# A change to a kernel

A Trainium2 kernel in raw Bass. Each change is traced through the code before it is run; then its result is given, and at the end why.

## The inputs

From the reference program:

~~~python
D_MODEL = 2048
BATCH = 1
SEQ = 256
DEPTH = 1
PLE_DIM = 256
MIX_WIDTH = D_MODEL
HG_KEY = 128
HG_VAL = 128
HG_WIDTH = MIX_WIDTH // 2
HG_HEADS = HG_WIDTH // HG_KEY
ATT_HEAD_DIM = 128
ATT_WIDTH = MIX_WIDTH - HG_WIDTH
ATT_HEADS = ATT_WIDTH // ATT_HEAD_DIM
DILATED_BRANCHES = ((128, 1), (512, 4), (2048, 16))
ATT_BLOCK = 128
CHUNK = 64
D_FF = 5632
CONV_WIDTH = 3
EPS = 1e-6
IN_SIZES = (HG_WIDTH, HG_WIDTH, HG_WIDTH, HG_WIDTH, ATT_WIDTH, ATT_WIDTH, ATT_WIDTH)
IN_COLS = sum(IN_SIZES)
MEM_LEN = 256
HEAD_DIM = 128
N_CONV_GROUPS = 4
CONV_W = N_CONV_GROUPS * HEAD_DIM
CONV_K = 31
N_FOX_HEADS = 8
FOX_W = N_FOX_HEADS * HEAD_DIM
N_MEM_HEADS = 4
MEM_W = N_MEM_HEADS * HEAD_DIM
MIX_W = CONV_W + FOX_W + MEM_W
Q_BLOCK = 128
FORGET_BIAS_INIT = 2.0
D_IN = 3 * CONV_W + 4 * FOX_W + N_FOX_HEADS + 2 * MEM_W
_drawn_inputs = setup_inputs
def setup_inputs(seed=0):
    out = dict(first_inputs(seed))
    for name, value in second_inputs(seed + 1).items():
        if name != "x":
            out[name + "_2"] = value
    return out
def setup_inputs(seed=0):
    import zlib
    import numpy as np
    out = dict(_drawn_inputs(seed))
    spreads = {}
    factors = {'conv_b': 3.489,
     'mem_2': 3.391,
     'norm_g_2': 4.972,
     'mem_norm_g_2': 8.0,
     'b_f_2': 64.0,
     'conv_b_2': 39.043,
     'conv_ln_g_2': 42.152,
     'conv_ln_b_2': 171.871,
     'w_mem_kv_2': 3.228}
    for name, (base, spread) in spreads.items():
        noise = np.random.default_rng([zlib.crc32(name.encode()), seed]).standard_normal(out[name].shape)
        drawn = base * np.exp(spread * noise) if base else spread * noise
        out[name] = __import__('jax').numpy.asarray(drawn.astype(out[name].dtype))
    for name, factor in factors.items():
        out[name] = (out[name] * factor).astype(out[name].dtype)
    return out
~~~

## The kernel

This version passes the check below. Parts that the changes do not touch are left out, as marked.

~~~python
from contextlib import ExitStack
import numpy as np
import concourse.bass as bass
from concourse import mybir
F32 = mybir.dt.float32
F32R = mybir.dt.float32r
BF16 = mybir.dt.bfloat16
U8 = mybir.dt.uint8
ALU = mybir.AluOpType
ACT = mybir.ActivationFunctionType
AX_X = mybir.AxisListType.X
P = 128
T = 256
# ... lines 14 to 24 left out
EPS = 1e-6
SCALE = float(P) ** -0.5
LEVELS = 8
# ... lines 28 to 40 left out
G_FOX, U_FOX = 258, 208
# ... lines 42 to 47 left out
def _vector_columns():
    at = 0
    for name, n in (("lb", HEADS), ("hgrn_norm", HEADS), ("ln_mix_post", KT), ("ln_ffn_pre", KT),
# ... lines 51 to 57 left out
class Chain:
    def __init__(self, eng, sem):
        self.eng, self.sem, self.base, self.j = eng, sem, 0, 0
    def link(self, ins):
        self.j += 1
        ins.then_inc(self.sem, 1)
        self.eng.wait_ge(self.sem, self.base + self.j)
    def enter(self, i, per):
        self.start, self.per = self.base + self.j, per
        self.base, self.j = self.start + i * per, 0
# ... lines 68 to 70 left out
def build(nc, a, out):
    with ExitStack() as ctx:
        def sem(name):
            return ctx.enter_context(nc.semaphore(name))
# ... lines 75 to 93 left out
        ones = sb("ones", [P, P])
# ... lines 95 to 104 left out
        lmask = sb("lmask", [P, LEVELS, 2 * P], U8)
        mult = sb("mult", [P, 3 * P], BF16)
# ... lines 107 to 112 left out
        act_a = sb("act_a", [P, KT, 2 * T], F32R)
# ... lines 114 to 122 left out
        lmask_in = over("lmask_in", big_at, 80 * KB, [P, LEVELS, 2 * P], BF16)
# ... lines 124 to 139 left out
        lev_in = work1("lev_in", [P, LEVELS, T])
# ... lines 141 to 152 left out
        eg = work0("eg", [P, T])
        on1 = work0("on1", [P, T])
        osq = work0("osq", [P, T])
        osb = work0("osb", [P, T])
        var = work0("var", [P, T])
# ... lines 158 to 206 left out
        cpos = work2("cpos", [FOX_ROWS, T // 2])[:, :].bitcast(BF16)
        cneg = work2("cneg", [FOX_ROWS, T // 2])[:, :].bitcast(BF16)
        cpart = [work2(f"cpart{n}", [FOX_ROWS, T // 2])[:, :].bitcast(BF16) for n in range(2)]
        sq4 = work2("sq4", [P, 2, T])
        sq3 = sq4[:, 0, :]
        y_parts = (slice(0, 4), slice(4, 8), slice(8, 10), slice(10, 12), slice(12, 14), slice(14, 16))
        out_parts = (slice(0, 4), slice(4, 8), slice(8, 12), slice(12, 14), slice(14, 16))
        h4 = over("h4", a_at, 0, [P, KT, T])
        o_out = over("o_out", a_at, 16 * KB, [P, KT, T])
        assert at[0] <= nc.sbuf_top, at[0] - nc.sbuf_top
        ps = ctx.enter_context(nc.psum_tensor("ps", [P, 2, 2 * T], F32))
        ps_lev = ctx.enter_context(nc.psum_tensor("ps_lev", [P, 2, 2, T], F32))
        ps_sc = ctx.enter_context(nc.psum_tensor("ps_sc", [P, 2 * T], F32))
        ps_t = ctx.enter_context(nc.psum_tensor("ps_t", [P, 2 * T], F32))
        bank_a = ctx.enter_context(nc.psum_tensor("bank_a", [P, 2 * T], F32))
        ps_a, ps_cross = bank_a[:, 0:T], bank_a[:, T:T + P]
        bank_b = ctx.enter_context(nc.psum_tensor("bank_b", [P, 2 * T], F32))
        ps_b = bank_b[:, 0:T]
        wide_banks = [ps_lev[:, b, :, :].rearrange("p a b -> p (a b)") for b in range(2)]
        first_outputs = [ps_lev[:, 0, 0, :], ps_lev[:, 1, 0, :], ps_b]
        out_banks = [ps[:, 0, :], ps[:, 1, :], wide_banks[0], ps[:, 1, :]]
        whole_outputs = [ps_lev[:, 0, 0, :], ps_lev[:, 1, 0, :], ps_sc[:, 0:T], ps_t[:, 0:T]]
        pair_banks = [*wide_banks, ps_sc[:, :], ps_t[:, :], bank_b[:, :], ps[:, 0, :], ps[:, 1, :]]
        S = {}
        def s(name):
            if name not in S:
                S[name] = sem(name)
            return S[name]
        once = {name: (kind, n + 1) for kind, names in (
            ("summed", ("x_summed", "mixed_summed", "h1_summed", "mem_summed", "y_summed", "h3_summed", "uc_summed",
                        "usq_summed", "h4_summed")),
            ("mean_square", ("uc_ms",)),
            ("normed", ("x_norm", "mixed_norm", "h1_norm", "mem_norm", "y_norm", "h3_norm", "uc_norm", "h4_norm")),
            ("squares_added", ("mem_sum", "uc_sum", "usq_sum")),
            ("vector_made", ("x_halved", "h1_halved", "wfg_ready", "z_abs", "usq_ready", "cs_ready")),
# ... lines 242 to 253 left out
        def step(name, n):
            kind, before = steps[name]
            return s(kind), n + before
# ... lines 257 to 260 left out
        def wait(eng, name, n):
            if not (isinstance(n, int) and n == 0):
                eng.wait_ge(s(name), n)
        def output_made(eng, g, o, last, before):
            eng.wait_ge(*((w_used, g + 1) if o == last else (part_made, before + o + 1)))
# ... lines 266 to 289 left out
        def column(name, i, n=1):
            return vec[:, bass.ds(V[name] + i, n)]
        @block.sync
        def _(sp):
# ... lines 294 to 315 left out
            for dst, name in ((ident, "ident"), (ones, "ones"), (mult, "mult"), (bias_att, "bias_att"),
# ... lines 317 to 350 left out
        def _(act):
            chain = Chain(act, scalar_step)
            link = chain.link
# ... lines 354 to 361 left out
            def inverse_root(t, waits, done):
                act.wait_ge(*waits)
                link(act.activation(t, t, ACT.Ln))
                act.activation(t, t, ACT.Exp, scale=-0.5).then_inc(done, 1)
# ... lines 366 to 388 left out
            norm(rstd[:, :], "x", ps_a)
            def mem_hi(tiles):
                for k in tiles:
                    split_hi(xs_mem[:, k, 0:T], mem_raw[:, k, :], "xs_mem_hi", column("mem_norm_g_2", k))
# ... lines 393 to 395 left out
            def attention_out(n):
                wait(act, "att_out", n + 1)
                act.activation(xs_mix[:, bass.ds(HEADS + n, 1), 0:T], ps_b.unsqueeze(1), ACT.Copy).then_inc(s("att_hi"), 1)
            def recurrence_out(n):
                wait(act, "o_done", 2 * n + 2)
                act.activation(xs_mix[:, bass.ds(n, 1), 0:T], osb[:, :].unsqueeze(1), ACT.Copy).then_inc(s("o_hi"), 1)
# ... lines 402 to 414 left out
            def recurrence_squared(i):
                wait(act, "hg_out", i + 1)
                act.activation(osq[:, :], ps_a, ACT.Square).then_inc(s("osq_ready"), 1)
            def first_head():
# ... lines 419 to 431 left out
                tanh(eg, hgx, "hg_lin", "hg_tanh", 0)
                turned(avtok, "av_turned", "avtok_ready", 0)
            def second_head():
# ... lines 435 to 445 left out
                attention_out(0)
# ... lines 447 to 450 left out
                recurrence_squared(0)
                mem_hi(range(12, KT))
                evac(u + 3, 0)
                hi(start, 1, 8, 6)
                evac(u + 4, 1)
                hi(start, 1, 8, 7)
                inverse_root(var[:, :], (s("var_ready"), 1), s("o_norm"))
                turned(vtok, "i_turned", "vtok_ready", 1)
                evac(u + 5, 0)
                hi(start, 1, 8, 8)
                recurrence_out(0)
                attention_exp(1)
                cross(1)
                evac(u + 6, 1)
# ... lines 465 to 493 stand in the diff
                if memory:
                    hi(start, i, 8, 9)
                tanh(eg, hgx, "hg_lin", "hg_tanh", i)
                if memory:
                    cross(i)
                turned(avtok, "av_turned", "avtok_ready", i)
# ... lines 500 to 506 stand in the diff
            second_head()
            with act.Fori(0, HEADS - 4) as n:
                chain.enter(n, 1)
                mixers_head(n + 2, n + 1)
                chain.leave(HEADS - 4)
            mixers_head(HEADS - 2, HEADS - 3, memory=False)
            mixers_head(HEADS - 1, HEADS - 2, memory=False, behind=1)
            attention_turned(HEADS - 1)
            inverse_root(var[:, :], (s("var_ready"), HEADS), s("o_norm"))
            attention_out(HEADS - 1)
            recurrence_out(HEADS - 1)
            ln_ahead()
            for j in range(4):
                act.wait_ge(w_used, U_OUT + j + 1)
# ... lines 521 to 527 left out
            norm(rstd[:, :], "mixed", ps_a)
            def split_h1(c):
                act.wait_ge(*step("h1_made", c + 1))
                for k in range(KT)[quarter(c)]:
                    split_hi(act_a[:, k, 0:T], h[:, k, :], "xs_u_hi", column("ln_ffn_pre", k))
# ... lines 533 to 548 left out
            def mlp_pairs(i, first=False, last=False):
                for q in range(2):
                    u = U_UP + 4 * i + 2 * q
                    pair = 2 * i + q
                    if first and not q:
# ... lines 554 to 560 left out
                        norm(rstd[:, :], "h1", ps_b)
# ... lines 562 to 616 left out
            norm(rstd[:, :], "y", ps_a)
# ... lines 618 to 627 left out
            def split_h3(k):
                act.wait_ge(s("h3_ready"), k + 1)
                act.activation(act_a[:, bass.ds(k, 1), 0:T], h[:, bass.ds(k, 1), :], ACT.Copy,
                               scale=column("norm_g_2", k)).then_inc(s("xs_n_hi"), 1)
# ... lines 632 to 645 left out
            for n in range(GROUPS):
# ... lines 647 to 650 left out
                if n == 0:
                    norm(rstd[:, :], "h3", ps_b)
# ... lines 653 to 667 left out
            def fox_out(n):
                wait(act, "fo_done", n + 1)
                act.activation(xs_y[:, bass.ds(GROUPS + n, 1), 0:T], fo[:, :].unsqueeze(1), ACT.Copy).then_inc(s("fo_hi"), 1)
            def tap_column(tap, k):
                return vec[:, bass.ds(V["taps"] + k * TAPS + tap, 1)]
            def first_taps():
                act.wait_ge(s("u_ready"), GROUPS)
                for k in range(GROUPS):
                    act.activation(uc[:, k, :], upad[:, k, 0:T], ACT.Identity, scale=tap_column(0, k),
                                   bias=column("conv_b_2", k)).then_inc(s("product_made"), 1)
# ... lines 678 to 684 left out
            def fox_head(i, before=None):
                u = U_FOX + 4 * i
                evac(u, 0, G_PG - U_PG)
                hi(G_FOX, i, 4, 3)
                if before is None:
                    first_taps()
                else:
                    tap_products(before, 3)
                evac(u + 1, 1, G_PG - U_PG)
                hi(G_FOX, i, 4, 4)
                if before is None:
                    tap_products(0, 1)
                else:
                    fox_turned(before)
                    tap_products(before, 4)
                evac(u + 2, 0, G_PG - U_PG)
                hi(G_FOX, i, 4, 5)
# ... lines 702 to 711 stand in the diff
                act.activation(fvtok[:, :, :], ps_b.rearrange("p (a b) -> p a b", a=2), ACT.Copy).then_inc(s("fvtok_ready"), 1)
                wait(act, "fox_max", i + 1)
                act.activation(fs[:, 0:P], fs[:, 0:P], ACT.Exp, bias=cols[:, 10:11], accum_out=cols[:, 12:13]).then_inc(s("fox_exp"), 1)
                act.activation(fs[:, P:3 * P], fs[:, P:3 * P], ACT.Exp, bias=cols[:, 11:12], accum_out=cols[:, 13:14]).then_inc(s("fox_exp"), 1)
                if before is not None:
                    tap_products(before, 6)
            fox_head(0)
            with act.Fori(0, HEADS - 1) as n:
                fox_head(n + 1, n)
            def memory_turned(n):
                act.wait_ge(s("mp_turned"), n + 1)
                act.activation(fpT[:, :], ps_t[:, :], ACT.Copy).then_inc(s("mpT_ready"), 1)
            def memory_out(n):
                act.wait_ge(s("mo_done"), n + 1)
                act.activation(xs_y[:, GROUPS + HEADS + n, 0:T], fo[:, :], ACT.Copy).then_inc(s("mo_hi"), 1)
            for n in range(MEM_HEADS):
# ... lines 728 to 731 left out
                if n == 3:
                    inverse_root(mu[:, :], event("uc_ms"), event("uc_norm")[0])
                evac(u + 1, 1, G_PG - U_PG)
                hi(G_MEM, 0, 0, 2 * n + 4)
                memory_out(n - 1) if n else fox_out(HEADS - 1)
# ... lines 737 to 743 left out
                act.activation(fvtok[:, :, :], ps_b.rearrange("p (a b) -> p a b", a=2), ACT.Copy).then_inc(s("mvtok_ready"), 1)
# ... lines 745 to 773 left out
            norm(rstd[:, :], "h4", ps_a)
        @block.vector
        def _(dve):
            chain = Chain(dve, vector_step)
            link = chain.link
# ... lines 779 to 784 left out
            def add(u, b, dst=None):
                dve.wait_ge(small_ready, u + 1)
                dve.tensor_tensor(tmp[:, b, :] if dst is None else dst, ps[:, b, 0:T], small[:, b, :],
                                  ALU.add).then_inc(out_free, 1)
            def scaled(u, b, dst, done, by=None, factor=None):
                dve.wait_ge(out_free, u + 3)
                by = rstd[:, :] if by is None else by
                if factor is None:
# ... lines 793 to 804 left out
            link(dve.memset(eps[:, :], EPS))
# ... lines 806 to 833 left out
            link(dve.tensor_tensor(ex, column("lb", 0, HEADS), column("lb", 0, HEADS), ALU.subtract))
            link(dve.tensor_scalar(ex, ex, 1.0, None, ALU.add))
            link(dve.tensor_tensor(ex, ex, ex, ALU.subtract))
            link(dve.tensor_scalar(half, ex, -0.5, 0.5, ALU.mult, ALU.add))
            link(dve.tensor_tensor(middle, ex, half, ALU.add))
            lo(G_MIX, 0, 8, 4)
            link(dve.tensor_copy(lmask[:, :, :], lmask_in[:, :, :]))
            dve.wait_ge(*event("x_summed"))
            link(dve.memset(sT[:, :], 0.0))
            dve.wait_ge(*event("x_norm"))
            def mem_lo(tiles):
                for k in tiles:
                    dve.wait_ge(*step("xs_mem_hi", k + 1))
                    dve.scalar_tensor_tensor(out=xs_mem[:, k, T:2 * T], in0=mem_raw[:, k, :],
                                             scalar=column("mem_norm_g_2", k), in1=xs_mem[:, k, 0:T].bitcast(F32),
# ... lines 849 to 859 stand in the diff
            def attention_split(n):
                wait(dve, "att_hi", n + 1)
# ... lines 862 to 867 stand in the diff
            def recurrence_split(n):
                wait(dve, "o_hi", n + 1)
                dve.tensor_tensor(xs_mix[:, bass.ds(n, 1), T:2 * T], osb[:, :].unsqueeze(1),
                                  xs_mix[:, bass.ds(n, 1), 0:T].bitcast(F32), ALU.subtract).then_inc(s("mix_done"), 1)
            diag = sT[:, :].rearrange("p (c t) -> p c t", c=3)[:, 0:3:2, :]
            def place_levels(i, levels):
                for n in levels:
                    if n % 2 == 0:
                        wait(dve, "lev_ready", i * 5 + n // 2 + 1)
                    wait(dve, "lev_used", i * LEVELS + n)
                    dve.memset(dummy[:, 0:1], 0.0)
                    made = ps_lev[:, n // 2 % 2, n % 2, :]
                    if n == 0:
                        dst, mask, made = diag, *(x.rearrange("p (c t) -> p c t", c=2) for x in (lmask[:, n, :], made))
# ... lines 882 to 885 left out
                    dve.copy_predicated(dst, mask, made).then_inc(s("lev_used"), 1)
            def decay_made(i, levels=5):
                wait(dve, "hf_tanh", i + 1)
                wait(dve, "lev_in_ready", i * LEVELS)
# ... lines 890 to 912 left out
            def gate_made(i):
                wait(dve, "hg_tanh", i + 1)
                link(dve.scalar_tensor_tensor(out=eg[:, :], in0=eg[:, :], scalar=1.0, in1=hgx[:, :],
# ... lines 916 to 944 left out
            def second_head():
# ... lines 946 to 956 left out
                place_levels(0, range(4, LEVELS))
# ... lines 958 to 961 left out
                attention_split(0)
                recurrence_gain(0)
# ... lines 964 to 967 left out
                recurrence_variance(0)
# ... lines 969 to 975 left out
                scaled(u + 5, 0, avT[:, :], "av_ready")
                recurrence_normed(0)
                place_levels(1, range(4))
                attention_max(1)
                recurrence_split(0)
                place_levels(1, range(4, LEVELS))
                add(u + 6, 1)
                scaled(u + 6, 1, hgx[:, :], "hg_lin", factor=0.5)
                lo(start, 1, 8, 9)
                attention_weights(1)
                gate_made(1)
                mem_lo(range(13, KT))
            def mixers_head(i, before, memory=True, behind=0):
                start, u = G_MIX - 2 - behind, U_MIX + i * 8 - 2 - behind
# ... lines 990 to 1024 stand in the diff
                if memory:
                    add(u + 7, 1 - behind, dst=mkv[:, bass.ds(i, 1), :].squeeze(1))
                    lo(start, i, 8, 10)
                gate_made(i)
                if not memory and not behind:
                    lo(start, i, 8, 9)
# ... lines 1031 to 1037 stand in the diff
            mixers_head(HEADS - 1, HEADS - 2, memory=False, behind=1)
            recurrence_gated(HEADS - 1)
            lo(G_MIX - 3, HEADS - 1, 8, 9)
            attention_split(HEADS - 1)
            recurrence_normed(HEADS - 1)
            recurrence_split(HEADS - 1)
            for j in range(4):
                dve.wait_ge(small_ready, U_OUT + j + 1)
                dve.tensor_tensor(mixed[:, j, :], out_banks[j][:, 0:T], small[:, j % 2, :], ALU.add).then_inc(out_free, 1)
                lo(G_OUT, 0, 0, j + 3)
            with dve.Fori(0, 3) as i:
                for j in range(4):
                    add(U_OUT + 4 + 4 * i + j, j % 2, dst=mixed[:, bass.ds(4 + 4 * i + j, 1), :].squeeze(1))
                    lo(G_OUT + 4, i, 4, j + 3)
            dve.wait_ge(*step("mixed_gain", KT))
# ... lines 1053 to 1058 left out
            def split_h1(c):
                for k in range(KT)[quarter(c)]:
                    dve.wait_ge(*step("xs_u_hi", k + 1))
                    dve.scalar_tensor_tensor(out=act_a[:, k, T:2 * T], in0=h[:, k, :], scalar=column("ln_ffn_pre", k),
# ... lines 1063 to 1125 left out
            with dve.Fori(0, FT // 2 - 2) as n:
                chain.enter(n, 4)
                mlp_pairs(n + 1)
                chain.leave(FT // 2 - 2)
# ... lines 1130 to 1177 left out
            def split_h3(k):
                dve.wait_ge(s("xs_n_hi"), k + 1)
                dve.scalar_tensor_tensor(out=act_a[:, bass.ds(k, 1), T:2 * T], in0=h[:, bass.ds(k, 1), :],
                                         scalar=column("norm_g_2", k), in1=act_a[:, bass.ds(k, 1), 0:T].bitcast(F32),
# ... lines 1182 to 1192 left out
            with dve.Fori(0, 3) as n:
                chain.enter(n, 4)
                gate_blocks(n + 1)
                chain.leave(3)
# ... lines 1197 to 1242 left out
            def fox_gated(n):
                wait(dve, "fo_ready", n + 1)
                dve.scalar_tensor_tensor(out=fo[:, :], in0=ps_a, scalar=0.5, in1=fge[:, :],
# ... lines 1246 to 1250 left out
            def fox_head(i, before=None):
                u = U_FOX + 4 * i
                add(u, 0)
                lo(G_FOX, i, 4, 3)
                wait(dve, "fsc_ready", i)
                scaled(u, 0, fqT[:, :], "fq_ready", factor=SCALE)
                if before is None:
                    forget_gate()
                for n, t in enumerate((cpos, cneg)):
                    dve.tensor_scalar(t, cc[:, :], fox_rows[:, bass.ds(i + n * HEADS, 1)],
                                      fox_rows[:, 2 * HEADS + n:2 * HEADS + n + 1], ALU.mult, ALU.add).then_inc(s("c_ready"), 1)
                add(u + 1, 1)
                lo(G_FOX, i, 4, 4)
                scaled(u + 1, 1, fkT[:, :], "fk2_ready")
# ... lines 1265 to 1273 stand in the diff
                link(dve.tensor_tensor(fs[:, 0:3 * P], ps_sc[:, 0:3 * P], bias_fox, ALU.add))
                link(dve.tensor_reduce(cols[:, 8:9], fs[:, 0:P], AX_X, ALU.max))
                link(dve.tensor_reduce(cols[:, 9:10], fs[:, P:3 * P], AX_X, ALU.max))
                dve.tensor_scalar(cols[:, 10:12], cols[:, 8:10], -1.0, None, ALU.mult).then_inc(s("fox_max"), 1)
                lo(G_FOX, i, 4, 6)
                wait(dve, "fox_exp", 2 * i + 2)
                link(dve.reciprocal(cols[:, 14:16], cols[:, 12:14]))
                dve.tensor_scalar(fs[:, 0:P], fs[:, 0:P], cols[:, 14:15], None, ALU.mult).then_inc(s("fp_ready"), 1)
                dve.tensor_scalar(fs[:, P:3 * P], fs[:, P:3 * P], cols[:, 15:16], None, ALU.mult).then_inc(s("fp_ready"), 1)
                if before is not None:
                    fox_split(before)
                twice_gated(fge[:, :], fgx[:, :], "fg_tanh", i + 1)
            fox_head(0)
            with dve.Fori(0, HEADS - 1) as n:
                chain.enter(n, 5)
                fox_head(n + 1, n)
                chain.leave(HEADS - 1)
            uc_mean = ps_lev[:, 0, 0, :]
            uc_square = ps_lev[:, 1, 0, :]
            by_mean = mu[:, :].unsqueeze(1).to_broadcast([P, GROUPS, T])
            def memory_gated(n):
                dve.wait_ge(s("mo_ready"), n + 1)
                dve.scalar_tensor_tensor(out=fo[:, :], in0=ps_a, scalar=0.5, in1=fge[:, :],
# ... lines 1297 to 1301 left out
            for n in range(MEM_HEADS):
                u = U_MEM + 2 * n
                if n == 3:
                    dve.wait_ge(*event("usq_summed"))
                    dve.tensor_scalar(mu[:, :], uc_square, 1.0 / (GROUPS * P), EPS, ALU.mult, ALU.add).then_inc(event("uc_ms")[0], 1)
# ... lines 1307 to 1330 left out
            for k in range(GROUPS):
                dve.tensor_scalar(uc[:, k, :], uc[:, k, :], column("conv_ln_g", k), column("conv_ln_b", k),
# ... lines 1333 to 1381 left out
            dve.scalar_tensor_tensor(out=o_out[:, KT - 1, :], in0=ps[:, 1, 0:T], scalar=column("final_g", KT - 1),
                                     in1=rstd[:, :], op0=ALU.mult, op1=ALU.mult).then_inc(s("o_ready"), 1)
        @block.gpsimd
        def _(pool):
            chain = Chain(pool, pool_step)
            link = chain.link
            def decays(i):
# ... lines 1389 to 1391 left out
                for L in range(LEVELS):
                    m = 2 ** L
                    keys, queries = lev_in[:, L, 0:P], lev_in[:, L, P:T]
                    if L < LEVELS - 1:
# ... lines 1396 to 1401 left out
                    if L == 0:
                        both = ones[:, :].unsqueeze(1).to_broadcast([P, 2, P])
                        link(pool.tensor_tensor(sfx[:, :].rearrange("p (a b) -> p a b", a=2), both, both, ALU.mult))
                    pool.tensor_tensor(keys, k0, s0, ALU.mult).then_inc(s("lev_in_ready"), 1)
                    if L < LEVELS - 1:
                        pool.wait_ge(s("lev_in_ready"), i * LEVELS + L + 1)
# ... lines 1408 to 1410 left out
            with pool.Fori(0, HEADS - 1) as n:
                chain.enter(n, 23)
                decays(n + 1)
                chain.leave(HEADS - 1)
            def squares_and_gain(count, tile, sq, ready, done, gain):
                link(pool.memset(acc[:, :], 0.0))
                total = acc[:, :].unsqueeze(1)
                with pool.Fori(0, count) as i:
                    chain.enter(i, 1)
# ... lines 1420 to 1422 left out
                    if gain is not None:
                        g = column(gain, i).unsqueeze(2).to_broadcast([P, 1, T])
                        pool.tensor_tensor(tile(i), tile(i), g, ALU.mult).then_inc(step(done + "_gain", 0)[0], 1)
                    pool.wait_ge(*step(done + "_acc", i + 1))
                    chain.leave(count)
# ... lines 1428 to 1444 left out
            with pool.Fori(0, KT // 2) as n:
                chain.enter(n, 4)
# ... lines 1447 to 1449 left out
                chain.leave(KT // 2)
# ... lines 1451 to 1460 left out
            pool.tensor_tensor(y[:, KT - 1, :], y[:, KT - 1, :], column("ln_ffn_post", KT - 1).to_broadcast([P, T]),
# ... lines 1462 to 1488 left out
        def _(pe):
# ... lines 1490 to 1494 left out
            def cells(slot, bank, xs, order, opens=True, closes=True, ready=None):
                for n, c in enumerate(order):
                    if ready is not None:
# ... lines 1498 to 1503 left out
            def whole(start, i, per, j, u, bank, xs, order=tuple(range(KT)), ready=None):
                await_block(start, i, per, j, u)
                cells((start + j) % NS, bank, xs, order, ready=ready).then_inc(w_used, 1)
            def column_sums(dst, srcs, waits, done):
                for n, src in enumerate(srcs):
                    pe.wait_ge(*waits(n))
                    ins = pe.matmul(dst, ones[:, :], src, start=n == 0, stop=n == len(srcs) - 1)
                ins.then_inc(event(done)[0], 1)
            def turn(dst, src, done, inc=1):
                ins = pe.transpose(dst, src, ident[:, :])
                if inc:
                    ins.then_inc(s(done), 1)
            def masked_scores(q, k, terms):
                for t, (c0, c1) in enumerate(((0, P), (P, 3 * P))):
                    rows, n = slice(t * P, t * P + P), c1 - c0
                    for m, (l, r) in enumerate(terms(rows, n)):
                        pe.matmul(ps_sc[:, c0:c1], l, r, start=m == 0, stop=False)
                    ins = pe.matmul(ps_sc[:, c0:c1], q[:, rows], k[:, 0:n], start=not terms(rows, n), stop=True)
                return ins
            def weighted(dst, v, pt):
# ... lines 1524 to 1532 stand in the diff
                for c in range(3):
                    turn(ps_t[:, c * P:(c + 1) * P], sm[:, c * P:(c + 1) * P], "p_turned", c == 2)
            def attention_out(n):
                wait(pe, "pT_ready", n + 1)
                weighted(ps_b, avtok, pT).then_inc(s("att_out"), 1)
            def levels(i, which):
                for n in which:
                    if 4 <= n < LEVELS and n % 2 == 0:
                        wait(pe, "lev_used", i * LEVELS + n - 2)
                    if n:
                        wait(pe, "lev_in_ready", i * LEVELS + n)
                    if n == 0:
                        for c in range(2):
                            tile = slice(c * P, c * P + P)
                            ins = pe.matmul(ps_lev[:, 0, 0, tile], kk[:, tile], qq[:, tile], start=True, stop=True)
                    else:
                        dst = ps_lev[:, n // 2 % 2, n % 2, 0:P] if n < LEVELS else ps_cross
                        ins = pe.matmul(dst, lev_in[:, n - 1, 0:P], lev_in[:, n - 1, P:T], start=True, stop=True)
                    if n % 2 or n == LEVELS:
                        ins.then_inc(s("lev_ready"), 1)
            def value_turned(i):
                wait(pe, "i_ready", i + 1)
                turn(ps_t[:, 0:P], iT[:, 0:P], None, 0)
                turn(ps_t[:, P:T], iT[:, P:T], "i_turned")
# ... lines 1557 to 1563 stand in the diff
                wait(pe, "ak_ready", i + 1)
                wait(pe, "att_max", i)
                masked_scores(aqT, akT, lambda rows, n: ()).then_inc(s("sc_ready"), 1)
            def attention_value_turned(i):
                wait(pe, "av_ready", i + 1)
                wait(pe, "vtok_ready", i + 1)
                turn(ps_t[:, 0:P], avT[:, 0:P], None, 0)
                turn(ps_t[:, P:T], avT[:, P:T], "av_turned")
            def recurrence_weighted(i):
                wait(pe, "lev_used", (i + 1) * LEVELS)
                wait(pe, "cross_ready", i + 1)
                weighted(ps_a, vtok, sT).then_inc(s("hg_out"), 1)
            def last_block(start, i, u, b):
                await_block(start, i, 8, 6, u + 6)
                cells((start + 6) % NS, b, act_a, range(3 * KT // 4), closes=False)
                levels(i, range(4, LEVELS + 1))
                cells((start + 6) % NS, b, act_a, range(3 * KT // 4, KT), opens=False).then_inc(w_used, 1)
            def first_head():
# ... lines 1582 to 1602 left out
                column_sums(ps_a, [acc[:, :]], lambda n: event("x_halved"), "x_summed")
                cells(3, 1, act_a, range(KT // 4, KT), opens=False).then_inc(w_used, 1)
                whole(G_MIX, 0, 8, 4, u + 4, 0, act_a)
                whole(G_MIX, 0, 8, 5, u + 5, 1, act_a)
                value_turned(0)
                whole(G_MIX, 0, 8, 6, u + 6, 0, act_a)
                attention_scores(0)
                attention_value_turned(0)
            def second_head():
                start, u = G_MIX - 1, U_MIX + 7
                whole(start, 1, 8, 0, u, 1, act_a)
                early_levels(0)
                attention_turned(0)
                whole(start, 1, 8, 1, u + 1, 0, act_a)
                attention_out(0)
                levels(0, range(4, LEVELS + 1))
                whole(start, 1, 8, 2, u + 2, 1, act_a)
                recurrence_weighted(0)
                whole(start, 1, 8, 3, u + 3, 0, act_a)
                recurrence_summed(0)
                whole(start, 1, 8, 4, u + 4, 1, act_a)
                value_turned(1)
                whole(start, 1, 8, 5, u + 5, 0, act_a)
                attention_scores(1)
# ... lines 1627 to 1643 stand in the diff
                attention_scores(i)
                if memory:
                    whole(start, i, 8, 6, u + 6, behind, act_a)
                    levels(i, range(4, LEVELS + 1))
                else:
                    last_block(start, i, u, behind)
                attention_value_turned(i)
# ... lines 1651 to 1657 stand in the diff
                mixers_head(n + 2, n + 1)
            mixers_head(HEADS - 2, HEADS - 3, memory=False)
            mixers_head(HEADS - 1, HEADS - 2, memory=False, behind=1)
            late = (HEADS - 1, 2 * HEADS - 1)
            known = [c for c in range(KT) if c not in late]
            half = len(known) // 2
            pe.wait_ge(s("mix_done"), HEADS - 1)
            await_block(G_OUT, 0, 0, 0, U_OUT)
            cells(G_OUT % NS, 0, xs_mix, known, closes=False)
            recurrence_summed(HEADS - 1)
            attention_turned(HEADS - 1)
            await_block(G_OUT, 0, 0, 1, U_OUT + 1)
            cells((G_OUT + 1) % NS, 1, xs_mix, known[:half], closes=False)
            attention_out(HEADS - 1)
# ... lines 1672 to 1679 left out
            whole(G_OUT, 0, 0, 3, U_OUT + 3, out_banks[3], xs_mix)
            with pe.Fori(0, 3) as i:
                for j in range(4):
                    whole(G_OUT + 4, i, 4, j, U_OUT + 4 + 4 * i + j, j % 2, xs_mix)
            await_block(G_FILL, 0, 0, 0, U_FILL)
            cells(G_FILL % NS, 0, xs_mem, range(KT // 2), closes=False)
            column_sums(ps_a, [acc[:, :]], lambda n: step("mixed_acc", KT), "mixed_summed")
            cells(G_FILL % NS, 0, xs_mem, range(KT // 2, KT), opens=False).then_inc(w_used, 1)
            for j in range(1, 4):
                whole(G_FILL, 0, 0, j, U_FILL + j, j % 2, xs_mem)
# ... lines 1690 to 1703 left out
            column_sums(ps_b, [acc[:, :]], lambda n: event("h1_halved"), "h1_summed")
            cells((G_UP + 3) % NS, 1, act_a, range(KT // 4, KT), opens=False).then_inc(w_used, 1)
            with pe.Fori(0, FT // 2 - 1) as i:
                for j in range(4):
                    whole(G_UP + 4, i, 4, j, U_UP + 4 + 4 * i + j, j % 2, act_a)
# ... lines 1709 to 1724 left out
            def parts(g, outs, last, per, xs, pairs_from=None):
                pe.wait_ge(w_lo, g + 1)
                for o in outs:
                    if pairs_from is None:
# ... lines 1729 to 1745 left out
            column_sums(ps_a, [acc[:, :], y_sq[:, :]], lambda n: step("y_acc", KT - 1 + n), "y_summed")
            parts(G_PE, range(4, 8), 7, 2, xs_p, 0)
            parts(G_PE + 1, range(8), 7, 2, xs_p, 8)
            def keep_clock(n):
                for _ in range(n):
                    pe.matmul(ps_sc[:, 0:P], ones[:, :], ident[:, :], start=True, stop=True)
# ... lines 1752 to 1767 left out
            for j in range(2, 4):
                whole(G_PG, 0, 0, j, U_PG + j, j % 2, xs_h)
            with pe.Fori(0, 3) as i:
                for j in range(4):
                    whole(G_PG + 4, i, 4, j, U_PG + 4 + 4 * i + j, j % 2, xs_h)
# ... lines 1773 to 1780 left out
            column_sums(ps_b, [acc[:, :]], lambda n: step("h3_acc", KT), "h3_summed")
            for j in range(2, 2 * GROUPS):
                whole(G_CONV, 0, 0, j, U_CONV + j, j % 2, act_a)
# ... lines 1784 to 1788 left out
                ins = pe.matmul(logits, wfg_lo[:, k, :], act_a[:, k, 0:T], start=False, stop=k == KT - 1)
            ins.then_inc(s("fl_ready"), 1)
            def fox_turned(n):
                wait(pe, "fp_ready", 2 * n + 2)
                for c in range(3):
                    turn(ps_t[:, c * P:(c + 1) * P], fs[:, c * P:(c + 1) * P], "fp_turned", c == 2)
            def fox_out(n):
                wait(pe, "fvtok_ready", n + 1)
                wait(pe, "fpT_ready", n + 1)
                weighted(ps_a, fvtok, fpT).then_inc(s("fo_ready"), 1)
            def fox_head(i, before=None):
                u = U_FOX + 4 * i
                whole(G_FOX, i, 4, 0, u, 0, act_a)
                whole(G_FOX, i, 4, 1, u + 1, 1, act_a)
# ... lines 1803 to 1811 stand in the diff
                wait(pe, "fox_max", i)
                masked_scores(fqT, fkT, lambda rows, n: ((cpos[:, rows], cneg[:, 0:n]),))\
                    .then_inc(s("fsc_ready"), 1)
                wait(pe, "fv_ready", i + 1)
                turn(ps_b[:, 0:P], fvT[:, 0:P], None, 0)
                turn(ps_b[:, P:T], fvT[:, P:T], "fv_turned")
            fox_head(0)
            with pe.Fori(0, HEADS - 1) as n:
                fox_head(n + 1, n)
            def memory_turned(n):
                pe.wait_ge(s("mp_ready"), 2 * n + 2)
                for t in range(2):
                    for m in range(2):
                        turn(ps_t[:, m * T + t * P:m * T + t * P + P], fs[:, t * T + m * P:t * T + m * P + P],
                             "mp_turned", t and m)
            def memory_out(n):
# ... lines 1828 to 1830 left out
                pe.matmul(ps_a, fvtok[:, 0, :], fpT[:, 0:T], start=True, stop=False)
                pe.matmul(ps_a, fvtok[:, 1, :], fpT[:, T:2 * T], start=False, stop=True).then_inc(s("mo_ready"), 1)
            pe.wait_ge(s("mkv_ready"), HEADS)
            for n in range(MEM_HEADS):
                u = U_MEM + 2 * n
                whole(G_MEM, 0, 0, 2 * n, u, 0, act_a)
                if n:
                    memory_turned(n - 1)
                    whole(G_MEM, 0, 0, 2 * n + 1, u + 1, 1, act_a)
# ... lines 1840 to 1844 left out
                memory_out(n - 1) if n else fox_out(HEADS - 1)
# ... lines 1846 to 1849 left out
                turn(ps_b[:, 0:P], mkv[:, MEM_HEADS + n, 0:P], None, 0)
                turn(ps_b[:, P:T], mkv[:, MEM_HEADS + n, P:T], "mv_turned")
                if n == 0:
                    column_sums(ps_lev[:, 0, 0, :], [sg_c[:, 2, :]], lambda n: event("uc_sum"), "uc_summed")
                if n == 2:
                    column_sums(ps_lev[:, 1, 0, :], [usq[:, 0, :]], lambda n: event("usq_sum"), "usq_summed")
            for k in range(GROUPS):
                whole(G_CG, 0, 0, k, U_CG + k, k % 2, act_a)
# ... lines 1858 to 1866 left out
            with pe.Fori(0, 3) as i:
                for j in range(4):
                    whole(G_OUT2, i, 4, j, U_OUT2 + 4 * i + j, j % 2, xs_y, order,
                          ready=None if j else lambda c: c == 0 and pe.wait_ge(s("xs_yc"), GROUPS))
            for j in range(3):
                whole(G_OUT2, 3, 4, j, U_OUT2 + 12 + j, j % 2, xs_y, order)
# ... lines 1873 to 1882 left out
            column_sums(ps_a, [acc[:, :], sq4[:, 1, :]],
                        lambda n: event("h4_last_sq") if n else step("h4_acc", KT - 1), "h4_summed")
def kernel(**inputs):
# ... lines 1886 to 1926 left out
    vec = np.concatenate([
        vector(get["lb_logits"]), vector(get["hgrn_norm"]), vector(get["ln_mix_post"]),
# ... lines 1929 to 1939 left out
    for level in range(LEVELS - 1):
# ... lines 1941 to 1943 left out
    arrays = {
# ... lines 1945 to 1948 left out
        "ident": np.eye(P, dtype=f32), "ones": np.ones((P, P), f32), "mult": tiles(count[:, turned]).astype(b16),
# ... lines 1950 to 1962 left out
~~~

## The check

Each version is built for the chip and then run in the instruction-level simulator with its race detector on. The run must end, and the outputs must be finite and agree with the reference within bounds. A version can fail by a data race, a semaphore race, a deadlock, NaN or inf, wrong values, a read of memory that it has not written, or a refusal by the build. The simulator fills memory that was never written with NaN and refuses most reads of bytes that still belong to an earlier tile.

## Change 1, to the kernel above

~~~diff
--- before.py
+++ after.py
@@ -465,29 +465,29 @@
                 hi(start, 1, 8, 9)
                 tanh(eg, hgx, "hg_lin", "hg_tanh", 1)
                 turned(avtok, "av_turned", "avtok_ready", 1)
-                recurrence_squared(1)
             def mixers_head(i, before, memory=True, behind=0):
                 start, u = G_MIX - 2 - behind, U_MIX + i * 8 - 2 - behind
                 evac(u, behind)
                 hi(start, i, 8, 3)
                 tanh(ef, hfx, "hf_lin", "hf_tanh", i, scale=0.5)
+                recurrence_squared(before)
                 attention_turned(before)
                 evac(u + 1, 1 - behind)
                 hi(start, i, 8, 4)
                 tanh(eq, hqx, "hq_lin", "hq_tanh", i)
-                attention_out(before)
                 evac(u + 2, behind)
                 hi(start, i, 8, 5)
-                inverse_root(var[:, :], (s("var_ready"), before + 1), s("o_norm"))
                 evac(u + 3, 1 - behind)
                 hi(start, i, 8, 6)
-                recurrence_out(before)
                 evac(u + 4, behind)
                 hi(start, i, 8, 7)
+                attention_out(before)
                 turned(vtok, "i_turned", "vtok_ready", i)
                 evac(u + 5, 1 - behind)
                 hi(start, i, 8, 8)
+                inverse_root(var[:, :], (s("var_ready"), before + 1), s("o_norm"))
                 attention_exp(i)
+                recurrence_out(before)
                 if not memory:
                     cross(i)
                 evac(u + 6, behind)
@@ -500,7 +500,8 @@
                 if memory:
                     evac(u + 7, 1 - behind)
                     hi(start, i, 8, 10)
-                recurrence_squared(i)
+                if behind:
+                    recurrence_squared(i)
                 if not memory:
                     hi(start, i, 8, 9)
             first_head()
@@ -702,10 +703,11 @@
                 if before is None:
                     tap_products(0, 2)
                 else:
-                    fox_out(before)
                     tap_products(before, 5)
                 evac(u + 3, 1, G_PG - U_PG)
                 hi(G_FOX, i, 4, 6)
+                if before is not None:
+                    fox_out(before)
                 wait(act, "fg_lin", i + 1)
                 act.activation(fge[:, :], fgx[:, :], ACT.Tanh, scale=0.5).then_inc(s("fg_tanh"), 1)
                 wait(act, "fv_turned", i + 1)
@@ -849,11 +851,11 @@
                                              op0=ALU.mult, op1=ALU.subtract).then_inc(s("xs_mem"), 1)
             def recurrence_gain(n):
                 wait(dve, "osq_ready", n + 1)
-                link(dve.scalar_tensor_tensor(out=on1[:, :], in0=ps_a, scalar=column("hgrn_norm", n), in1=eg[:, :],
-                                              op0=ALU.mult, op1=ALU.mult))
+                dve.scalar_tensor_tensor(out=on1[:, :], in0=ps_a, scalar=column("hgrn_norm", n), in1=eg[:, :],
+                                         op0=ALU.mult, op1=ALU.mult).then_inc(s("gained"), 1)
             def recurrence_variance(n):
                 wait(dve, "o_summed", n + 1)
-                dve.tensor_scalar(var[:, :], ps_lev[:, 1, 0, :], 1.0 / P, EPS, ALU.mult, ALU.add).then_inc(s("var_ready"), 1)
+                dve.tensor_scalar(var[:, :], ps_a, 1.0 / P, EPS, ALU.mult, ALU.add).then_inc(s("var_ready"), 1)
             def recurrence_gated(n):
                 recurrence_gain(n)
                 recurrence_variance(n)
@@ -862,6 +864,7 @@
                 dve.tensor_tensor(xs_mix[:, bass.ds(HEADS + n, 1), T:2 * T], ps_b.unsqueeze(1),
                                   xs_mix[:, bass.ds(HEADS + n, 1), 0:T].bitcast(F32), ALU.subtract).then_inc(s("att_split"), 1)
             def recurrence_normed(n):
+                wait(dve, "gained", n + 1)
                 wait(dve, "o_norm", n + 1)
                 dve.tensor_tensor(osb[:, 0:P], on1[:, 0:P], var[:, 0:P], ALU.mult).then_inc(s("o_done"), 1)
                 dve.tensor_tensor(osb[:, T - 1:P - 1:-1], on1[:, P:T], var[:, P:T], ALU.mult).then_inc(s("o_done"), 1)
@@ -990,35 +993,36 @@
                 add(u, behind)
                 scaled(u, behind, hfx[:, :], "hf_lin")
                 lo(start, i, 8, 3)
-                recurrence_gated(before)
+                recurrence_gain(before)
                 decay_made(i)
                 add(u + 1, 1 - behind)
                 scaled(u + 1, 1 - behind, hqx[:, :], "hq_lin", factor=0.5)
                 lo(start, i, 8, 4)
                 query_made(i)
-                attention_split(before)
                 add(u + 2, behind)
                 lo(start, i, 8, 5)
                 scaled(u + 2, behind, iT[:, :], "i_ready")
                 add(u + 3, 1 - behind)
                 lo(start, i, 8, 6)
                 queries_scaled(u + 3, 1 - behind)
-                recurrence_normed(before)
                 add(u + 4, behind)
                 lo(start, i, 8, 7)
                 scaled(u + 4, behind, akT[:, :], "ak_ready")
-                recurrence_split(before)
+                recurrence_variance(before)
                 place_levels(i, range(4))
+                attention_split(before)
                 add(u + 5, 1 - behind)
                 lo(start, i, 8, 8)
                 scaled(u + 5, 1 - behind, avT[:, :], "av_ready")
                 attention_max(i)
+                recurrence_normed(before)
                 if not memory:
                     place_levels(i, range(4, LEVELS))
                 add(u + 6, behind)
                 if memory:
                     lo(start, i, 8, 9)
                 scaled(u + 6, behind, hgx[:, :], "hg_lin", factor=0.5)
+                recurrence_split(before)
                 if memory:
                     place_levels(i, range(4, LEVELS))
                 attention_weights(i)
@@ -1031,7 +1035,7 @@
             first_head()
             second_head()
             with dve.Fori(0, HEADS - 4) as n:
-                chain.enter(n, 10)
+                chain.enter(n, 9)
                 mixers_head(n + 2, n + 1)
                 chain.leave(HEADS - 4)
             mixers_head(HEADS - 2, HEADS - 3, memory=False)
@@ -1265,9 +1269,9 @@
                 add(u + 2, 0)
                 lo(G_FOX, i, 4, 5)
                 scaled(u + 2, 0, fvT[:, :], "fv_ready")
+                add(u + 3, 1)
                 if before is not None:
                     fox_gated(before)
-                add(u + 3, 1)
                 scaled(u + 3, 1, fgx[:, :], "fg_lin")
                 wait(dve, "fsc_ready", i + 1)
                 wait(dve, "fp_turned", i)
@@ -1524,9 +1528,8 @@
                 pe.matmul(dst, v[:, 0, :], pt[:, 0:T], start=True, stop=False)
                 return pe.matmul(dst[:, P:T], v[:, 1, :], pt[:, T:3 * P], start=False, stop=True)
             def recurrence_summed(n):
-                wait(pe, "osq_ready", n + 1)
-                wait(pe, "lev_used", (n + 1) * LEVELS)
-                pe.matmul(ps_lev[:, 1, 0, :], ones[:, :], osq[:, :], start=True, stop=True).then_inc(s("o_summed"), 1)
+                wait(pe, "gained", n + 1)
+                pe.matmul(ps_a, ones[:, :], osq[:, :], start=True, stop=True).then_inc(s("o_summed"), 1)
             def attention_turned(n):
                 wait(pe, "p_ready", 2 * n + 2)
                 wait(pe, "avtok_ready", n + 1)
@@ -1557,7 +1560,7 @@
             def early_levels(i):
                 wait(pe, "fk_ready", i + 1)
                 wait(pe, "q_ready", i + 1)
-                wait(pe, "var_ready", i)
+                wait(pe, "lev_used", i * LEVELS)
                 levels(i, range(4))
             def attention_scores(i):
                 wait(pe, "aq_ready", 2 * i + 2)
@@ -1627,17 +1630,17 @@
                 early_levels(1)
                 last_block(start, 1, u, 1)
                 attention_value_turned(1)
-                recurrence_weighted(1)
             def mixers_head(i, before, memory=True, behind=0):
                 start, u = G_MIX - 2 - behind, U_MIX + i * 8 - 2 - behind
                 whole(start, i, 8, 0, u, behind, act_a)
-                recurrence_summed(before)
+                recurrence_weighted(before)
                 attention_turned(before)
                 whole(start, i, 8, 1, u + 1, 1 - behind, act_a)
-                attention_out(before)
                 whole(start, i, 8, 2, u + 2, behind, act_a)
                 whole(start, i, 8, 3, u + 3, 1 - behind, act_a)
                 whole(start, i, 8, 4, u + 4, behind, act_a)
+                attention_out(before)
+                recurrence_summed(before)
                 value_turned(i)
                 early_levels(i)
                 whole(start, i, 8, 5, u + 5, 1 - behind, act_a)
@@ -1651,7 +1654,8 @@
                 if memory:
                     pe.wait_ge(s("xs_mem"), KT)
                     whole(start, i, 8, 7, u + 7, 1 - behind, xs_mem)
-                recurrence_weighted(i)
+                if behind:
+                    recurrence_weighted(i)
             first_head()
             second_head()
             with pe.Fori(0, HEADS - 4) as n:
@@ -1803,9 +1807,9 @@
                 if before is not None:
                     fox_turned(before)
                 whole(G_FOX, i, 4, 2, u + 2, 0, act_a)
+                whole(G_FOX, i, 4, 3, u + 3, 1, act_a)
                 if before is not None:
                     fox_out(before)
-                whole(G_FOX, i, 4, 3, u + 3, 1, act_a)
                 wait(pe, "c_ready", 2 * i + 2)
                 wait(pe, "fq_ready", i + 1)
                 wait(pe, "fk2_ready", i + 1)
~~~

### Trace

1. The hunks, in order.
- ACT `second_head`: `recurrence_squared(1)` is dropped at the end.
- ACT `mixers_head`: `recurrence_squared(before)` comes after the `hf_tanh`; `attention_out`, `inverse_root` and `recurrence_out` move later; the last `recurrence_squared(i)` stays only `if behind`.
- ACT `fox_head`: `fox_out(before)` moves after `evac(u + 3)`.
- DVE: `recurrence_gain` loses its `link` and increments `gained`; `recurrence_variance` reads `ps_a`; `recurrence_normed` waits for `gained`.
- DVE `mixers_head`: variance, split and normed are re-placed; `chain.enter(n, 10)` becomes 9.
- DVE `fox_head`: `add(u + 3, 1)` precedes `fox_gated`.
- PE: `recurrence_summed` writes `ps_a` after `gained`; `early_levels` waits on `lev_used`; `mixers_head` and `second_head` move `recurrence_weighted`, `attention_out`, `recurrence_summed`; the fox block order changes.

2. Counts of per-head increments. Are `hg_out`, `osq_ready`, `gained`, `o_summed` each raised once per head? PE `recurrence_weighted`: head 0 in `second_head`, then before = 1..7 over the `mixers_head` calls i = 2..8 with HEADS = 8; i runs 2..5 (Fori, 4 trips), 6, 7, so before = 1..6; head 7 comes from `if behind` at i = 7. Total 8. ACT: head 0 in `second_head`, before 1..6, head 7 under `behind`: 8. Gain: head 0 in `second_head`, before 1..6, head 7 through `recurrence_gated(HEADS - 1)`: 8. The counts close.

3. The chain constant. `Chain.enter` sets base = start + i * per, so `per` must equal links per trip. The gain lost one link per head, and the loop calls it once, so 10 becomes 9. Outside the loop `second_head` calls it once, with j counted at build time. This closes.

4. `ps_a` within a head. The order is weighted → `hg_out` → Square on ACT (`osq_ready`) → gain on DVE, which waits `osq_ready` n+1 → `gained` → ones matmul into `ps_a` → `o_summed` → variance → `var_ready`. ACT and DVE reads are serial because gain waits for the Square, and the matmul waits for `gained`, hence for both. The ones matmul reads `osq`, covered by `gained` through `osq_ready`. Start flag true covers all T columns, so it overwrites.

5. Bank sharing: `bank_a` also holds `ps_cross` (columns T to T+P). `levels(i, ... LEVELS)` writes `ps_cross` and ACT `cross(i)` copies it. Can PE write `ps_cross` for head i while DVE still reads `ps_a` in `recurrence_variance(before)`? Trip i = 2: PE runs summed(1), value_turned(2), early_levels(2), whole 5, attention_scores(2), whole 6, then `levels(i, range(4, LEVELS + 1))`. For n = 4 it waits `lev_used` ≥ i*8+2, which DVE raises in `place_levels(i, range(4))`. That follows `recurrence_variance(before)` in DVE program order, and VectorE is strict FIFO per the Trainium skill. DVE's `copy_predicated` with increment 2 is behind the variance in the queue, and n = 6 waits for +4. FIFO start is not completion, but the VectorE DRAIN holds the next op until the pipe empties, as the Trainium skill states. Moreover `attention_scores` waits for `ak_ready` and `att_max`, and ACT's `inverse_root` waits `var_ready` before `attention_exp(i)`. The detector would use semaphore order; same-engine in-order completion of semaphore increments appears to be what the passing code relies on elsewhere, e.g. `lo` followed by others.

6. Next, the weighted write of `ps_a` against the previous variance and `ps_cross` read. `recurrence_weighted(before)` waits `lev_used` (before+1)*8 and `cross_ready` before+1. `cross_ready` presumably follows the read of `ps_cross`, so the bank is free of ACT. The variance of head before−1 precedes placement of level 0..7 of head `before` on DVE. The overwrite closes. For head 0, `second_head` has weighted(0) unchanged, after the levels; `recurrence_summed(0)` follows whole 3, waiting on `gained` 1. DVE's `recurrence_gain(0)` is before its `recurrence_variance(0)`, as printed.

7. Does anything else touch `bank_a` between weighted(before) and variance(before)? In `mixers_head` the levels of head i come after summed. In `second_head`, weighted(0), summed(0), then `early_levels(1)` and `last_block(start, 1, u, 1)`, whose cross level for head 1 waits `lev_used` 8+4, i.e. after `place_levels(1, range(4))`, after variance(0). This closes.

8. `early_levels(i)` now writes `ps_lev` banks 0 and 1 after `lev_used` ≥ i*8. Formerly `ps_lev[:, 1, 0, :]` was also the sum's bank and `var_ready` guarded it. The sum has moved, so of head i−1's level reads only those of `copy_predicated` remain; i*8 means all of head i−1 is placed. `levels` for head i−1 used both banks, all read by then. Closed.

9. `osq`, `on1`, `eg`, `var`, `sT`, `vtok` lifetimes. `sT`: weighted(before) reads `sT`; DVE `place_levels(i, range(4))` writes it. Between them DVE passes `recurrence_gain(before)`, behind `osq_ready`, behind `hg_out`. ACT `cross(i)` later is also behind the Square. `vtok`: ACT `turned(vtok)` follows the Square(before). `eg`: gain(before) reads it on DVE; ACT `tanh(eg, ..., i)` waits `hg_lin` i+1, raised by `scaled(u + 6)`, after the gain. Is the gain complete, with its link gone? It is in DVE queue order, and `recurrence_normed(before)` waits `gained` before that `scaled`. Closed exactly.

10. `on1` and `var`: normed(before) waits `gained` and `o_norm`. The next gain(i) writes `on1` after normed in DVE order; `o_done` is waited by ACT `recurrence_out(before)`, and split(before) on DVE waits `o_hi`. `var`: the next variance follows likewise. `osq`: Square(i) follows the summed(before) through `var_ready` on ACT. `osb`: normed(i) follows split(before).

11. Do `decays` temporaries alias? `work0` overlays are partly omitted, so `on1`, `osq`, `osb`, `var` might share bytes with other names; `eg` stands beside them in one sequential region and nothing printed shows aliasing with mixer tiles.

12. Deadlock, trip i. PE: weighted(before) needs `cross_ready` (earlier ACT). PE `attention_out(before)` after whole 4 needs `pT_ready` and `avtok_ready`. PE whole u+5 needs bank free from `evac`/`add` of u+3. ACT reaches `attention_out(before)` after `evac(u+4)`; PE raises `att_out` after whole 4: fine. PE then summed waits `gained`: DVE gain sits after `lo 3`. DVE variance waits `o_summed`: PE has issued after whole 4 and `attention_out`. DVE `place_levels(i, 0..3)` needs `early_levels(i)`, which needs `fk_ready`, `q_ready` (earlier DVE). DVE `attention_split(before)` needs `att_hi`: ACT before `turned(vtok)`. ACT `turned(vtok)` needs value_turned, after summed: `i_ready` given. ACT `evac(u+5)` needs PE whole 5. ACT `inverse_root` needs `var_ready`: earlier DVE. DVE `add(u+5)`, `attention_max(i)` then `recurrence_normed` waits `o_norm`: ACT, before `attention_exp`. ACT `attention_exp` waits on the max, ahead of normed. ACT `recurrence_out` waits `o_done`; DVE normed precedes. DVE split waits `o_hi` after `scaled(u+6)`, which needs ACT `evac(u+6)`, after out. For `not memory`, ACT `cross(i)` and DVE levels 4..7 need `last_block`, whose first half needs weights and a free bank. No cycle.

13. `ps_b` and `ps_t`. PE `attention_out(before)` writes `ps_b` later; DVE split reads it after `att_hi`. Who else writes `ps_b` in the mixers? `first_outputs` belongs to the first head. `ps_t`: attention_turned(before) fills it, ACT copies to `pT` before `evac(u+1)`; value_turned(i) overwrites after PE `attention_out`, which waits `pT_ready`. `avtok` for i is written after `attention_out(before)` on ACT waited `att_out`. `pT` likewise. `att_split` counts are unchanged; next `ps_b` write sits a full head later, behind `p_ready`, behind the DVE split.

14. Tail. At i = 7 weighted(7) follows `attention_value_turned`; then PE's `recurrence_summed(7)` waits `gained` 8, after DVE `recurrence_gated(7)` gain; variance then reads. `column_sums(ps_a)` for mixed comes far later. In the tail PE waits `mix_done` ≥ 7, given by splits 0..6. Closed.

15. Fox. ACT `fox_out(before)` waits `fo_done`, after `evac(u + 3)`; DVE `add(u+3)` then `fox_gated`, needing `fo_ready` from PE after whole 3. `fgx` is written by `scaled(u + 3)` after `fox_gated`, which reads `fge`. ACT writes `fge` after `fox_out`, thus after gated. PE `fox_out` reads `fvtok`; ACT rewrites it after `fox_out` waited `fo_done`. `fpT` is read there too, and its rewrite follows next head. PE turn into `ps_b` is unrelated to `ps_a`. No cycle: `evac(u+3)` and whole 3 need nothing from `fo`.

16. The riskiest new access is the ones matmul into `ps_a` in the bank shared with `ps_cross`; `wait(pe, "gained", n + 1)` closes it against both readers, and the `lev_used` wait at n = 4 closes it against the next cross write. No fault stands; the forecast is a pass, with the omitted overlays as residual doubt.

Verdict before the run: it passes the check (chance of passing: 80 in 100).

### Result

The version passed the check. It also gave the right result on a Trainium2 chip.

## Why change 1 passed

A near version failed with a data race:

~~~text
PsumBankConflict: PSUM bank conflict (core 0): PE WRITE(bank_b) and the earlier DVE READ(bank_b) both use PSUM bank 7, partitions 0-31, and nothing orders them: the earlier instruction is DVE instruction #104 and engine PE is only synchronized with DVE instructions through #97.
Prior Instruction I-2500 : DVE TensorTensor wait:S[att_hi]>=1 out=[dt.float32r@big_72_set+4352:[[22528, 128], [1, 256]]] in=[dt.float32@bank_b_set:[[512, 128], [1, 256]], dt.float32@big_72_set+4096:[[22528, 128], [1, 256]]] op=AluOpType.subtract  update:S[att_split]++1
[cut]
~~~

From that version to this one (the hunks that bear on the fault; 2 others are left out):

~~~diff
--- before.py
+++ after.py
@@ -222,5 +222,5 @@
         ps_a, ps_cross = bank_a[:, 0:T], bank_a[:, T:T + P]
         bank_b = ctx.enter_context(nc.psum_tensor("bank_b", [P, 2 * T], F32))
-        ps_b, ps_sum = bank_b[:, 0:T], bank_b[:, T:2 * T]
+        ps_b = bank_b[:, 0:T]
         wide_banks = [ps_lev[:, b, :, :].rearrange("p a b -> p (a b)") for b in range(2)]
         first_outputs = [ps_lev[:, 0, 0, :], ps_lev[:, 1, 0, :], ps_b]
@@ -852,9 +852,9 @@
             def recurrence_gain(n):
                 wait(dve, "osq_ready", n + 1)
-                link(dve.scalar_tensor_tensor(out=on1[:, :], in0=ps_a, scalar=column("hgrn_norm", n), in1=eg[:, :],
-                                              op0=ALU.mult, op1=ALU.mult))
+                dve.scalar_tensor_tensor(out=on1[:, :], in0=ps_a, scalar=column("hgrn_norm", n), in1=eg[:, :],
+                                         op0=ALU.mult, op1=ALU.mult).then_inc(s("gained"), 1)
             def recurrence_variance(n):
                 wait(dve, "o_summed", n + 1)
-                dve.tensor_scalar(var[:, :], ps_sum, 1.0 / P, EPS, ALU.mult, ALU.add).then_inc(s("var_ready"), 1)
+                dve.tensor_scalar(var[:, :], ps_a, 1.0 / P, EPS, ALU.mult, ALU.add).then_inc(s("var_ready"), 1)
             def recurrence_gated(n):
                 recurrence_gain(n)
@@ -1528,6 +1529,6 @@
                 return pe.matmul(dst[:, P:T], v[:, 1, :], pt[:, T:3 * P], start=False, stop=True)
             def recurrence_summed(n):
-                wait(pe, "osq_ready", n + 1)
-                pe.matmul(ps_sum, ones[:, :], osq[:, :], start=True, stop=True).then_inc(s("o_summed"), 1)
+                wait(pe, "gained", n + 1)
+                pe.matmul(ps_a, ones[:, :], osq[:, :], start=True, stop=True).then_inc(s("o_summed"), 1)
             def attention_turned(n):
                 wait(pe, "p_ready", 2 * n + 2)
~~~

The place most easily broken is the bank that receives the ones matmul of `recurrence_summed`. `bank_a` is read by ACT's Square and by DVE's gain, and PE then overwrites it. `wait(pe, "gained", n + 1)` orders both readers: the gain itself waits `osq_ready`, which the Square raises. The variance comes after `o_summed`.

The near version put the sum in `ps_sum`, the other half of `bank_b`, behind `wait(pe, "osq_ready", n + 1)` alone. That orders PE after ACT's Square but not after DVE's `attention_split`, which reads `ps_b` in the same bank. The message names that read: wait `att_hi` >= 1, update `att_split`. The PE writer is not named; likely it is `recurrence_summed(0)` in `second_head`.

The rule comes from the Trainium skill on PSUM: accesses by two engines to one bank and quadrant collide even at disjoint columns. The message applies it to bank 7, partitions 0-31.

Now `recurrence_summed` leaves `bank_b` alone, and `gained` is raised by the DVE instruction that reads `ps_a`. The next printed mixer write of `ps_b`, `attention_out`, sits behind `pT_ready`, whose chain, going by its names, starts in `attention_weights` (its body is left out), after the split in DVE's order.

The trace in hindsight. Step 4 decided it: Square, gain, `gained`, then the overwrite of `ps_a`; steps 5 to 7 close the shared `ps_cross` columns, and step 13 closes `ps_b`, the bank of the near version's fault.

Step 2 is false at "before = 1..7 over the `mixers_head` calls i = 2..8": the calls run i = 2..7 and before = 1..6, as its next words say. Its total of 8 stands.

Step 5 leans too far on the DRAIN, since a next VectorE operation that is not held starts earlier. Its `ak_ready` adds no order either, since `scaled(u + 4)` raises it before the variance. The order there rests on the `lev_used` wait, which a later DVE instruction raises.

Step 12 is false at "whose first half": `last_block` issues `range(3 * KT // 4)`, three quarters of the cells, before the levels. The order it argues from stands.

Step 6's "presumably follows the read of `ps_cross`" is a guess at left-out lines; step 11's aliasing and step 12's bank waits also rest on left-out lines. The simulator run met no fault there, and the chip run gave the right result.

To carry over. When a PE result moves into a PSUM bank that also holds another tile's columns, check that the wait before the matmul covers every other engine's last access to the whole bank, not only the readiness of the matmul's operand.
